# A change to a kernel

A Trainium2 kernel in raw Bass. Each change is traced through the code before it is run; then its result is given, and at the end why.

## The inputs

From the reference program:

~~~python
D_MODEL = 1024
BATCH = 1
SEQ = 256
DEPTH = 2
N_MIXERS = 2
N_MOBA = (DEPTH + 1) // 2
N_GDN = DEPTH // 2
MOBA_HEAD_DIM = 128
MOBA_HEADS = D_MODEL // MOBA_HEAD_DIM
MOBA_WIDTH = MOBA_HEADS * MOBA_HEAD_DIM
MOBA_BLOCK = 256
MOBA_TOP_K = 3
MOBA_Q_CHUNK = 64
MOBA_IN = 4 * MOBA_WIDTH
GDN_HEAD_DIM = 128
GDN_HEADS = D_MODEL // GDN_HEAD_DIM
GDN_WIDTH = GDN_HEADS * GDN_HEAD_DIM
GDN_CONV = 4
GDN_CHUNK = 64
GDN_IN = 4 * GDN_WIDTH + 2 * GDN_HEADS
DEEPNORM_ALPHA = (2.0 * DEPTH) ** 0.25
DEEPNORM_BETA = (8.0 * DEPTH) ** -0.25
LN_EPS = 1e-5
RMS_EPS = 1e-6
L2_EPS = 1e-6
ADA_INIT_SCALE = 0.1
NEG = -1e30
DEPTH_2 = 1
F32 = jnp.float32
EPS = 1e-6
MEM_LEN = 256
GRID_W = 64
CONV_W = 3
ML_HEADS = 4
ML_HEAD_DIM = 128
ML_WIDTH = ML_HEADS * ML_HEAD_DIM
ML_CHUNK = 64
NA_HEADS = 8
NA_HEAD_DIM = 64
NA_WIDTH = NA_HEADS * NA_HEAD_DIM
NA_WIN_ROWS_MAX = 8
NA_WIN_COLS = 16
XA_HEADS = 4
XA_HEAD_DIM = 128
XA_WIDTH = XA_HEADS * XA_HEAD_DIM
N_BRANCHES = 3
D_FF = 2816
def setup_inputs(seed=0):
    out = dict(first_inputs(seed))
    for name, value in second_inputs(seed + 1).items():
        if name != "x":
            out[name + "_2"] = value
    return out
def setup_inputs(seed=0):
    import zlib
    import numpy as np
    out = dict(_drawn_inputs(seed))
    spreads = {}
    factors = {'ln_g': 3.083,
     'gdn_norm_w': 25.836,
     'b_ml_igate_2': 64.0,
     'b_ml_conv_2': 21.582,
     'ml_norm_g_2': 19.131,
     'na_rpb_2': 28.637,
     'mem_norm_g_2': 8.0,
     'b_merge_gate_2': 8.0,
     'b_ffn_conv_2': 20.674,
     'ln_b': 4.091,
     'ffn_norm_g_2': 5.72}
    for name, (base, spread) in spreads.items():
        noise = np.random.default_rng([zlib.crc32(name.encode()), seed]).standard_normal(out[name].shape)
        drawn = base * np.exp(spread * noise) if base else spread * noise
        out[name] = __import__('jax').numpy.asarray(drawn.astype(out[name].dtype))
    for name, factor in factors.items():
        out[name] = (out[name] * factor).astype(out[name].dtype)
    return out
~~~

## The kernel

This version passes the check below. Parts that the changes do not touch are left out, as marked.

~~~python
from contextlib import ExitStack
import numpy as np
import concourse.bass as bass
from concourse import mybir
F32 = mybir.dt.float32
F32R = mybir.dt.float32r
ALU = mybir.AluOpType
ACT = mybir.ActivationFunctionType
X = mybir.AxisListType.X
P = 128
D = 1024
KT = D // P
S = 256
NEG = -1e30
DEPTH = 2
ALPHA = (2.0 * DEPTH) ** 0.25
LN_EPS = 1e-5
EPS = 1e-6
FF = 2816
# ... lines 20 to 26 stand in the diff
RAW = 4
ADA = 48
STAGES = [("moba_in", 32), ("moba_out", 8), ("gdn_in", 32), ("gdn_out", 8),
          ("mem_kv", 8), ("w_in", 32), ("merge", 24), ("branch", 12), ("w_out", 8), ("ffn_up", 44),
          ("ffn_down", FT)]
FIRST = {}
_n = 0
for _name, _count in STAGES:
    FIRST[_name] = _n
# ... lines 36 to 42 stand in the diff
LOADED["moba_in"] = MIXED - 2 * 12
STRIDE = {n: 8 if n == "moba_in" else 4 for n in FIRST}
STEP = {n: 2 if n == "moba_in" else 1 for n in FIRST}
COUNT = dict(STAGES)
def place(name, n):
    if name == "moba_in" and n < ROWS:
        return n
    if name == "moba_in" and n < 12:
        return OPENED[n - ROWS]
    if name == "moba_in" and n >= 28:
        return PLAIN + n - 28
    return LOADED[name] + STRIDE[name] * (n // GROUP) + STEP[name] * (n % GROUP)
PARAMS = [("c", 8), ("ada_b", 48), ("ln_g", 16), ("ln_b", 16), ("gdn_conv", 96), ("gdn_norm", 1),
          ("ml_conv", 24), ("ml_conv_b", 8), ("ml_norm", 4), ("mix_norm", 8), ("mem_norm", 8),
          ("merge_b", 24), ("ffn_norm", 8), ("ffn_conv", 66), ("ffn_conv_b", 22),
          ("a_log", 1), ("dt_bias", 1), ("b_ig", 1), ("b_fg", 1)]
PCOL = {}
_n = 0
for _name, _count in PARAMS:
    PCOL[_name] = _n
# ... lines 63 to 69 stand in the diff
    CCOL[_name] = _n
    _n += _count
NCONST = _n
ML_ROWS = 36
PAIRS = [("na", h) for h in range(0, 8, 2)] + [("xa", h) for h in range(0, 4, 2)]
def build(nc, io):
    ctx = ExitStack()
    with ctx:
        _program(nc, io, ctx)
def _program(nc, io, ctx):
    def sb(name, shape, dt=F32):
        return ctx.enter_context(nc.sbuf_tensor(name, shape, dt))
# ... lines 82 to 109 left out
    def sem(name):
        name = shared.get(name, name)
        if name not in sems:
            sems[name] = ctx.enter_context(nc.semaphore(name))
        return sems[name]
    def after(name, n):
        return sem(name), n + start.get(name, 0)
# ... lines 117 to 123 left out
    SPARE = (FT - KT) * S
    core_a = nc.alloc_sbuf_tensor_at("core_a", [P, SPARE], F32, offset=in_hi_end - 4 * SPARE)
    core_b = nc.alloc_sbuf_tensor_at("core_b", [P, SPARE], F32, offset=in_lo_end - 4 * SPARE)
# ... lines 127 to 139 left out
    cs_wide = sb("cs_wide", [P, KT, 32])[:]
# ... lines 141 to 146 left out
    ps = ctx.enter_context(nc.psum_tensor("ps", [P, 8, 512], F32))
    def area(at, *shape, of=work):
        v = of[:, at:at + int(np.prod(shape))]
        return v.rearrange("p (a b) -> p a b", a=shape[0]) if len(shape) == 2 else v
# ... lines 151 to 154 left out
    gdn_wg = area(0, KT, 40, of=late_tiles)
    ml_wg = area(320, KT, 64 + ML_ROWS, of=late_tiles)
    sq_of = {"ln0": proj[:, 24:32, :], "mem": sq, "ln1": sq, "mix": sq, "ffn": sq}
    h_t = area(2048, KT, S)
    vnat = [area(3072, 512, of=part) for part in (core_a, core_b)]
# ... lines 160 to 163 left out
    bias = [area(2048 + 512 * n, 2, S, of=part) for part in (core_a, core_b) for n in range(2)]
# ... lines 165 to 170 left out
    gsq = area(4096, 4, S)
    kv_flat = memkv[:].rearrange("p a b -> p (a b)")
    vnat_flat = mem_vnat[:].rearrange("p a b -> p (a b)")
    moba_vnat = area(0, 2, D, of=kv_flat)
    lg["moba"] = [area(512 * n, 2, S, of=vnat_flat) for n in range(2)]
    pt["moba"] = area(4096, 2, S)
    gated = [area(4608, S), area(4864, S)]
    HEADS, MATS, C = 8, 16, 64
    lt, aqk = area(0, MATS, P), area(2048, MATS, P)
    dec = [area(2048 + 512 * g, 4, P) for g in range(4)]
    kdg = area(0, MATS, P, of=kv_flat)
    qg = area(0, HEADS, P, of=vnat_flat)
# ... lines 183 to 188 stand in the diff
    tt_full = proj[:, 16:24, :].rearrange("p a (m c) -> p (a m) c", c=P)
    ct = area(0, MATS, C, of=core_b)
    pm = area(2048, MATS, C, of=core_a)
    u0, wn = ([area(1024 * n + 512 * p, 4, P) for p in range(2)] for n in range(2))
    s1, v1 = ([area(1024 * n + 512 * p, 4, P, of=core_b) for p in range(2)] for n in range(2))
    osq = [area(2048, 4, S, of=core_b), area(4096, 4, S)]
    ffn_size = area(3072, S)
    flat_proj = proj[:].rearrange("p a b -> p (a b)")
    ada_in = [area(2048 * n, PAIR * D, of=part) for n, part in
# ... lines 198 to 203 stand in the diff
    ident = consts[:, CCOL["ident"]:CCOL["ident"] + P]
    ones = consts[:, CCOL["one"]:CCOL["one"] + P]
    def pick(t, n):
        a = CCOL["pick"] + 15 - t
        return consts[:, a:a + n]
    def param(name, k=0, n=1, rows_=P):
        return params[0:rows_, PCOL[name] + k:PCOL[name] + k + n]
    def parity(n):
        return consts[:, CCOL["parity"] + n:CCOL["parity"] + n + 1]
    def strip(name, qt):
        a = CCOL[name] + P * (1 - qt)
        return consts[:, a:a + S]
    def half(bank, k):
        return ps[:, bank, k * S:(k + 1) * S]
    def flat(t):
        return t.rearrange("p a b -> p (a b)")
# ... lines 220 to 223 left out
    loaded, hi_done, lo_done, unit_done, taken = (sem(n) for n in
# ... lines 225 to 229 left out
    def _(sp):
        sp.dma_start(params[:], io["params"]).then_inc(sem("params_in"), 16)
        def load(g, src, i=None):
# ... lines 233 to 236 left out
            if i is not None or g >= 2:
                sp.wait_ge(sem(f"slot_in{(g - 2) % RAW}"), at * 16 + 16 * ((g - 2) // RAW + 1))
                sp.sem_inc(loaded, 1)
# ... lines 240 to 252 left out
        def landed(g):
            sp.wait_ge(sem(f"slot_in{g % RAW}"), 16 * (g // RAW + 1))
            sp.sem_inc(loaded, 1)
# ... lines 256 to 299 left out
        for g in (125, 126):
            sp.wait_ge(sem(f"slot_in{g % RAW}"), 16 * (g // RAW + 1))
            sp.sem_inc(loaded, 1)
# ... lines 303 to 308 left out
    def _(pe):
        def unit(u, tag=None, base=0, bank=None):
# ... lines 311 to 316 left out
            mm.then_inc(unit_done, 1)
# ... lines 318 to 342 left out
        def low_tiles(tag, base=0):
            for u in range(GROUP):
# ... lines 345 to 349 left out
                mm.then_inc(unit_done, 1)
# ... lines 351 to 388 left out
        def value_tile(k, bank, base=0):
            cols = slice((k % 2) * 512, (k % 2 + 1) * 512)
# ... lines 391 to 394 left out
            if k % 2:
                mm.then_inc(unit_done, 1)
# ... lines 397 to 403 left out
        def moba_attention(beside):
# ... lines 405 to 415 left out
            for h in range(8):
# ... lines 417 to 428 left out
                pe.wait_ge(taken, all_taken("moba_in", 28 + 4 * (h // 4)))
# ... lines 430 to 437 left out
        def pair_attention(pairs, beside):
# ... lines 439 to 455 left out
            def turned(i, e):
# ... lines 457 to 494 left out
            turned(0, 0)
            beside(2)
            turned(0, 1)
            beside(3)
            both_products(0)
            for i in range(1, len(pairs)):
# ... lines 501 to 503 left out
                turned(i, 0)
                beside(4 * i + 1)
                turned(i, 1)
# ... lines 507 to 516 left out
        def ada_products(p):
# ... lines 518 to 520 left out
            for k in range(KT):
                q = 32 * (k % 4)
                mm = pe.matmul(ps[q:q + 32, 4 + p % 2, 0:S], cs_wide[:, k, :], ada_in[p][:, k * S:(k + 1) * S],
# ... lines 524 to 533 left out
        def first_out(u):
            return half(u % GROUP, u // GROUP)
        def start_row(k, units):
            pe.wait_ge(lo_done, place("moba_in", k) + 1)
            pe.wait_ge(*after("in0_hi", k + 1))
            slot = k % GROUP
            for u in units:
                pe.matmul(first_out(u), w_hi[:, slot, u * P:(u + 1) * P], in_hi[:, k, :],
                          start=(k == 0 and u < GROUP), stop=False)
                pe.matmul(first_out(u), w_lo[:, slot, u * P:(u + 1) * P], in_hi[:, k, :], start=False, stop=False)
            pe.wait_ge(*after("in0_lo", k + 1))
            for u in units:
# ... lines 546 to 556 stand in the diff
        for k in range(KT - 1):
            ada_products(k + 1)
            start_row(k, bank_pairs[0])
            ada_columns(k + 1)
            start_row(k, [u for two in bank_pairs[1:] for u in two]).then_inc(unit_done, 1)
        for two in bank_pairs:
            start_row(KT - 1, two).then_inc(sem("first_banks"), 1)
        pe.sem_inc(unit_done, 1)
        for n in range(ROWS, 12):
            pe.wait_ge(lo_done, place("moba_in", n) + 1)
            pe.wait_ge(taken, GROUP + 2 * (n - ROWS + 1))
            unit(n % GROUP)
        project("moba_in", None, first_group=3, groups=3)
        def moba_values(n):
            b, j = divmod(n, GROUP)
            pe.wait_ge(lo_done, place("moba_in", 24 + n) + 1)
            if j == 0:
                pe.wait_ge(taken, all_taken("moba_in", 22 + 2 * b))
            value_piece(j, 2 * b)
        moba_values(0)
        pe.wait_ge(*after("consts_in", 16))
        pe.wait_ge(lo_done, MIXED)
        add_partitions(range(0, 1), "mod_gate")
# ... lines 580 to 583 left out
        opened = {7: (0, 1), 9: (2,), 12: (3,)}
# ... lines 585 to 597 left out
        def beside_moba(n):
            for k in value_tiles.get(n, ()):
                if k == 0:
                    pe.wait_ge(taken, all_taken("moba_in", 24))
                if k % 2 == 0:
                    pe.wait_ge(lo_done, place("moba_in", 28 + k // 2) + 1)
                value_tile(k, 2)
            for u in opened.get(n, ()):
                pe.wait_ge(lo_done, place("moba_out", u) + 1)
                pe.wait_ge(taken, all_taken("moba_in", 28 if u < 2 else 32))
# ... lines 608 to 615 left out
        for u in range(GROUP):
# ... lines 617 to 619 left out
            low_part(u, 7).then_inc(unit_done, 1)
        pe.wait_ge(*after("moba_out", 8))
        project_short("moba_out", None, base=8, first=4)
        def sum_total(out, tag, rest, name, summed=KT - 1, before_last=None):
            pe.wait_ge(*after(f"{tag}_total", summed - 1))
            pe.matmul(out, ones, stat[:, 0, :], start=True, stop=False)
            for k in range(summed, KT):
                if k == KT - 1 and before_last:
                    before_last()
                src, ready = rest(k)
# ... lines 630 to 635 left out
        def late_products(p):
            pe.wait_ge(sem("late_in"), 16 * 4)
            for k in range(KT):
                q = 32 * (k % 4)
                mm = pe.matmul(ps[q:q + 32, (6, 4)[p // 2], (p % 2) * S:(p % 2 + 1) * S], cs_wide[:, k, :],
# ... lines 641 to 669 left out
        def z_unit(n):
# ... lines 671 to 677 left out
            mm.then_inc(unit_done, 1)
# ... lines 679 to 700 left out
        def spread_decay():
            pe.wait_ge(*after("gdn_spread_rows", 4))
            for m in range(2):
                for g in range(4):
                    own = slice(32 * g, 32 * g + 8)
# ... lines 706 to 744 left out
        for b in range(4):
            r = slice(32 * b, 32 * b + 32)
# ... lines 747 to 753 left out
        z_unit(28)
        natural_k_again(2)
        natural_k_again(3)
        z_unit(29)
        gram_q(0)
        gram_q(1)
        def quarter(q):
            return slice(32 * q, 32 * q + 32)
        def low_half(b):
            return slice(C * b, C * b + 32)
        def high_half(b):
            return slice(C * b + 32, C * b + 64)
# ... lines 766 to 772 stand in the diff
                    mm = pe.matmul(ps[b, 4 + s, n * C:(n + 1) * C], tt[b, m, :], ident[b, b], start=True, stop=True)
            mm.then_inc(sem("gdn_tp"), 1)
        pe.wait_ge(*after("gdn_aqk", 1))
        z_unit(30)
        pe.wait_ge(*after("gdn_ct", 4))
        pe.wait_ge(taken, all_taken("gdn_in", 30))
        for s in range(2):
            pe.wait_ge(*after("gdn_t", s + 1))
            for m, n in mats(s):
                for b in (slice(0, C), slice(C, P)):
                    mm = pe.matmul(ps[b, s, n * C:(n + 1) * C], ct[b, m, :], tc[b, m, :], start=True, stop=True)
            mm.then_inc(sem("gdn_p"), 1)
        gram_q(2)
        for s in range(2):
            pe.wait_ge(*after("gdn_ps", s + 1))
            for m, n in mats(s):
                for b in (slice(0, C), slice(C, P)):
                    mm = pe.matmul(ps[b, 2 + 2 * s, n * C:(n + 1) * C], tt[b, m, :], pm[b, m, :], start=True, stop=True)
            mm.then_inc(sem("gdn_d"), 1)
            for m, n in mats(s):
                for b in (slice(0, C), slice(C, P)):
                    mm = pe.matmul(ps[b, 3 + 2 * s, n * C:(n + 1) * C], pm[b, m, :], tt[b, m, :], start=True, stop=True)
# ... lines 795 to 829 left out
        def heads(s):
            return [(q, slice(q * P, (q + 1) * P), 8 * s + 2 * q, 8 * s + 2 * q + 1) for q in range(4)]
        pe.wait_ge(taken, all_taken("gdn_in"))
        pe.wait_ge(*after("gdn_aqk", 4))
        pe.wait_ge(*after("gdn_vb", MATS))
# ... lines 835 to 880 left out
        def spread_roots(s):
            pe.wait_ge(*after("gdn_weighted", 2 * s + 2))
            pe.wait_ge(*after("gdn_rms", s + 1))
            for q in range(4):
                row = slice(32 * q, 32 * q + 1)
# ... lines 886 to 915 left out
        memory_pass(2).then_inc(unit_done, 1)
# ... lines 917 to 962 left out
        def unit_from(n):
# ... lines 964 to 969 left out
            mm.then_inc(unit_done, 1)
# ... lines 971 to 1019 left out
        for i in range(3):
# ... lines 1021 to 1024 left out
            for u in range(GROUP):
# ... lines 1026 to 1030 left out
                mm.then_inc(unit_done, 1)
# ... lines 1032 to 1056 left out
        def down(k, t):
            u = k % GROUP
            for c in range(2):
                cols = slice(c * 512, (c + 1) * 512)
# ... lines 1061 to 1067 left out
        for k in range(FT - GROUP):
            open_down(k)
            down(k, 0)
            down(k, 1).then_inc(unit_done, 1)
# ... lines 1072 to 1078 left out
    def _(act):
        act_in = [0]
        def link(ins):
            act_in[0] += 1
            ins.then_inc(sem("act_chain"), 1)
            act.wait_ge(*after("act_chain", act_in[0]))
        def high_part(r, u, i=None, stride=0):
            c = slice((r % PAIR) * UNIT * P, (r % PAIR + 1) * UNIT * P)
# ... lines 1087 to 1094 left out
        def high(name, n):
            if FIRST[name] + n >= GROUP:
                act.wait_ge(unit_done, FIRST[name] + n - GROUP + 1)
            high_part(place(name, n), n % GROUP)
        def project(name, evac, first_group=0, groups=None):
            first = FIRST[name]
            groups = COUNT[name] // GROUP if groups is None else groups
            with act.Fori(first_group, first_group + groups) as i:
                for u in range(GROUP):
                    act.wait_ge(unit_done, i * GROUP + (first + u + 1))
# ... lines 1105 to 1131 left out
        act.sem_inc(taken, GROUP)
        act.wait_ge(*after("params_in", 16))
        act.activation(cs[:], param("c", 0, 8), ACT.Silu).then_inc(sem("cs_ready"), 1)
        act.wait_ge(*after("cs_ready", 1))
        def copy_rows(k):
            act.wait_ge(sem("ada_rows"), k + 1)
            if k >= 2:
                act.wait_ge(sem("ada_columns"), k - 1)
            act.copy(ada_rows[k % 2], half(4 + k % 2, 0)).then_inc(sem("ada_copied"), 1)
        def first_input(k):
            act.wait_ge(*after("h0", k + 1))
            act.copy(in_hi[:, k, :], first_h[:, k, :]).then_inc(sem("in0_hi"), 1)
            act.activation(x_t[:, k, :], x_t[:, k, :], ACT.Copy, scale=ALPHA).then_inc(sem("x_alpha"), 1)
        copy_rows(0)
        act.wait_ge(sem("first_row_in"), 16)
# ... lines 1147 to 1153 stand in the diff
                high("moba_in", n)
            first_input(k + 1)
            for n in highs_behind.get(k, ()):
                high("moba_in", n)
        for u in range(GROUP):
# ... lines 1159 to 1168 stand in the diff
            act.copy(dst, half(n % GROUP if bank is None else bank, 0)).then_inc(taken, 1)
        def stream(name, n, dst):
            copy_out(name, n, dst)
            high(name, n + GROUP)
        def values_out(bank, dst):
            act.copy(dst[0], ps[:, bank, :]).then_inc(taken, 1)
            act.copy(dst[1], ps[:, bank + 1, :]).then_inc(taken, 3)
        def moba_attention(finish, beside, round_next):
            for h in range(9):
                if h < 8:
                    act.wait_ge(*after("moba_max", h + 1))
                    for qt in range(2):
# ... lines 1181 to 1188 left out
                if h < 8:
# ... lines 1190 to 1193 left out
                    act.copy(flat(pt["moba"])[:, 0:3 * P], ps[:, 6, 0:3 * P]).then_inc(sem("moba_pt"), 1)
                    round_next(2 * h)
        def pair_attention(pairs, finish, gate, round_next):
# ... lines 1197 to 1203 left out
            def turned_out(i, e):
# ... lines 1205 to 1209 left out
                act.copy(flat(pair_pt[e]), ps[:, 6, :]).then_inc(sem(f"{name}_pt"), 1)
# ... lines 1211 to 1245 left out
        act.wait_ge(taken, all_taken("moba_in", 24))
        act.activation(proj[:, 16:24, :], proj[:, 16:24, :], ACT.Silu).then_inc(sem("moba_z"), 1)
        root_table()
        def natural_v(b):
            act.wait_ge(unit_done, FIRST["moba_in"] + 28 + 4 * b)
            values_out(2 * b, [moba_vnat[:, t, b * 512:(b + 1) * 512] for t in range(2)])
        def beside_moba(n):
            if n in (1, 3, 5):
                high("moba_out", n // 2)
# ... lines 1255 to 1261 left out
        def after_pt(n):
            if n == 8:
                high("moba_out", 3)
        for n in range(28, 32):
            high("moba_in", n)
# ... lines 1267 to 1271 left out
        for n in range(KT):
            high("moba_out", n + GROUP)
# ... lines 1274 to 1304 left out
        for n in range(16, 24):
            act.wait_ge(unit_done, FIRST["gdn_in"] + n + 1)
            evac_conv(n // GROUP, n % GROUP)
            high("gdn_in", n + GROUP)
# ... lines 1309 to 1327 left out
        def z_out(n):
            act.wait_ge(unit_done, FIRST["gdn_in"] + n + 1)
            act.copy(proj[:, n, :], half(n % 2 if n < 30 else 6, 0)).then_inc(taken, 1)
            if n < 28:
                high("gdn_in", n + GROUP)
# ... lines 1333 to 1336 left out
        def decay(g):
            act.wait_ge(*after("gdn_diff", g + 1))
            act.activation(flat(dec[g]), flat(dec[g]), ACT.Exp).then_inc(sem("gdn_dec"), 1)
# ... lines 1340 to 1367 left out
        act.wait_ge(*after("gdn_zero", 1))
        act.wait_ge(*after("gdn_lt", 4))
        for b in range(4):
            c = slice(32 * (b % 2) + 16, 32 * (b % 2) + 32)
            r = slice(32 * b, 32 * b + 32)
            act.activation(ct[r, :, c], lt[r, :, 32 * b + 16:32 * b + 32], ACT.Copy, scale=parity(2)[r, :]
# ... lines 1374 to 1383 left out
        def low_half(b):
            return slice(C * b, C * b + 32)
        def high_half(b):
            return slice(C * b + 32, C * b + 64)
        def mats(s):
            return slice(8 * s, 8 * s + 8)
        def blocks(bank, n=C):
            return ps[:, bank, 0:8 * n].rearrange("p (m c) -> p m c", c=n)
        for s in range(2):
            act.wait_ge(*after("gdn_tp", s + 1))
            act.copy(tc[:, mats(s), :], blocks(4 + s)).then_inc(sem("gdn_t"), 1)
        z_out(30)
# ... lines 1396 to 1402 stand in the diff
        high("gdn_out", 1)
        z_out(31)
        for s in range(2):
            act.wait_ge(*after("gdn_p", 2 + s + 1))
            for b in range(2):
                ins = act.copy(pm[high_half(b), mats(s), 0:32], blocks(s, 32)[high_half(b), :, :])
            ins.then_inc(sem("gdn_ps"), 1)
        for s in range(2):
            act.wait_ge(*after("gdn_d", 2 + s + 1))
            act.mul(tc[high_half(0), mats(s), 0:32], blocks(2 + 2 * s, 32)[high_half(0), :, :], -1.0
                    ).then_inc(sem("gdn_t"), 1)
# ... lines 1414 to 1416 left out
        high("gdn_out", 2)
        for s in range(2):
# ... lines 1419 to 1423 left out
            act.mul(flat(wn[s]), ps[:, (7, 1)[s], :], -1.0).then_inc(sem("gdn_ws"), 1)
        high("gdn_out", 3)
        act.activation(proj[:, 24:32, :], proj[:, 24:32, :], ACT.Silu).then_inc(sem("gdn_silu"), 1)
        root_table()
        def output_squares(s, q):
            act.wait_ge(*after("gdn_ot", 2 * s + q + 1))
            act.activation(flat(osq[s][:, 2 * q:2 * q + 2, :]), ps[:, 2 + 2 * s + q, :], ACT.Square
# ... lines 1431 to 1450 left out
        for n in range(KT):
            high("gdn_out", n + GROUP)
# ... lines 1453 to 1459 left out
        def key_out(n):
            act.wait_ge(unit_done, FIRST["mem_kv"] + n + 1)
            act.copy(memkv[:, n, :], half(n, 0)).then_inc(taken, 1)
            high("mem_kv", n + GROUP)
# ... lines 1464 to 1466 left out
        for k in range(KT + 1):
# ... lines 1468 to 1471 left out
            if k >= 1:
                act.wait_ge(*after("ln1_x", k))
                if k == 7:
                    act.wait_ge(unit_done, FIRST["mem_kv"] + 5)
# ... lines 1476 to 1479 left out
        for n in range(4, 8):
            for k in (2 * n - 8, 2 * n - 7):
                square("mix", x_t, k)
            act.wait_ge(unit_done, FIRST["mem_kv"] + n + 1)
            high("mem_kv", n + GROUP)
        values_out(0, [mem_vnat[:, t, :] for t in range(2)])
        high("w_in", 4)
        high("w_in", 5)
# ... lines 1488 to 1491 left out
        high("w_in", 6)
        high("w_in", 7)
# ... lines 1494 to 1497 left out
        for n in range(GROUP, 2 * GROUP):
            copy_out("w_in", n, proj[:, n, :], last_bank(n))
            high("w_in", n + GROUP)
# ... lines 1501 to 1504 left out
        for n in range(8, 16):
            if n < 12:
                act.wait_ge(unit_done, FIRST["w_in"] + n + 1)
                high("w_in", n + GROUP)
# ... lines 1509 to 1525 left out
        def ml_exp(h):
            act.wait_ge(*after("ml_diff", h + 1))
            act.activation(flat(eb[h % 2]), flat(eb[h % 2]), ACT.Exp).then_inc(sem("ml_exp"), 1)
        def ml_stream(n):
            if 24 <= n < 28:
                act.wait_ge(unit_done, FIRST["w_in"] + n + 1)
                high("w_in", n + GROUP)
                if n == 27:
                    values_out(0, vnat)
            else:
                copy_out("w_in", n, proj[:, n, :], last_bank(n))
                if n != 30:
                    high("w_in", n + GROUP)
        ml_exp(0)
        for h in range(4):
# ... lines 1541 to 1547 left out
            act.copy(flat(pt["ml"]), ps[:, 7, :]).then_inc(sem("ml_pt"), 1)
            if h < 3:
                ml_stream(22 + 3 * h)
            else:
                high("w_in", 30 + GROUP)
# ... lines 1553 to 1556 left out
        inverse_root(flat(gsq), flat(ps[:, 6:8, :]), eps_col(EPS), 1.0 / P, "ml_root")
# ... lines 1558 to 1563 left out
        def gate(n):
            act.wait_ge(unit_done, FIRST["merge"] + n + 1)
# ... lines 1566 to 1580 left out
        pair_attention(PAIRS, finish, gate, lambda n: high("merge", n + GROUP))
# ... lines 1582 to 1589 left out
        for n in range(COUNT["branch"]):
            high("branch", n + GROUP)
# ... lines 1592 to 1595 left out
        for n in range(KT):
            high("w_out", n + GROUP)
# ... lines 1598 to 1605 left out
        def ffn(i, base):
            first = FIRST["ffn_up"] + GROUP * base
            for m in range(2):
                for u in (2 * m, 2 * m + 1):
                    act.wait_ge(unit_done, i * GROUP + (first + u + 1))
# ... lines 1611 to 1627 left out
        act.wait_ge(unit_done, FIRST["ffn_down"])
# ... lines 1629 to 1632 left out
        for n in range(FT - GROUP):
            high("ffn_down", n + GROUP)
# ... lines 1635 to 1651 left out
    def _(dve):
        count = [0]
        def link(ins):
            count[0] += 1
            ins.then_inc(sem("dve_chain"), 1)
            dve.wait_ge(*after("dve_chain", count[0]))
        def unit_at(r, i=None, stride=0):
            c = slice((r % PAIR) * UNIT * P, (r % PAIR + 1) * UNIT * P)
# ... lines 1660 to 1670 left out
            low_part(unit_at(LOADED[name] + STRIDE[name] + STEP[name] * u, i, STRIDE[name]), u)
        def project(name, before=None, first_group=0, groups=None):
            groups = COUNT[name] // GROUP if groups is None else groups
            with dve.Fori(first_group, first_group + groups) as i:
                for u in range(GROUP):
                    if before:
                        before(i, u)
                    low_in_loop(name, i, u)
        def split(tag, tiles, src, base=0):
            for k in range(tiles):
                dve.wait_ge(*after(f"{tag}_hi", k + 1))
                dve.tensor_tensor(in_lo[:, base + k, :], src(k), in_hi[:, base + k, :].bitcast(F32), ALU.subtract
# ... lines 1683 to 1688 stand in the diff
        link(dve.memset(cs_wide, 0.0))
        dve.sem_inc(sem("conv_free"), GROUP)
        dve.wait_ge(*after("params_in", 16))
        scale_b = param("ada_b", KT, KT)
        link(dve.tensor_scalar(scale_b, scale_b, 1.0, None, ALU.add))
        dve.wait_ge(*after("cs_ready", 1))
        dve.tensor_copy(cs_wide[:, :, 0:1], cs[:].rearrange("p (a b) -> p a b", b=1)).then_inc(sem("cs_wide"), 1)
        dve.memset(rows[:], 0.0)
        flat_mod = mod[:].rearrange("p a b -> p (a b)")
        def modulation(at, chunks, column, one_plus=None):
            link(dve.tensor_tensor(flat_mod[:, KT * at:KT * (at + chunks)], ps[:, 7, column:column + KT * chunks],
                                   param("ada_b", KT * at, KT * chunks), ALU.add))
# ... lines 1701 to 1707 left out
        for k in range(KT):
# ... lines 1709 to 1714 left out
            dve.tensor_scalar(first_h[:, k, :], x_t[:, k, :], mod[:, 0, 8 + k:9 + k], mod[:, 0, k:k + 1], ALU.mult, ALU.add
                              ).then_inc(sem("h0"), 1)
            for n in lows_ahead.get(k, ()):
                low("moba_in", n)
            dve.wait_ge(*after("in0_hi", k + 1))
            dve.tensor_tensor(in_lo[:, k, :], first_h[:, k, :], in_hi[:, k, :].bitcast(F32), ALU.subtract
                              ).then_inc(sem("in0_lo"), 1)
            for n in lows_behind.get(k, ()):
                low("moba_in", n)
        dve.wait_ge(*after("acc_zero", 1))
        def rest(k, r):
            dve.wait_ge(loaded, r // PAIR + 1)
# ... lines 1727 to 1740 stand in the diff
                dve.wait_ge(hi_done, i * GROUP + (12 + u + 1))
                low_part(unit_at(MIXED + 2 * u, i, 8), u)
                r = MIXED + 2 * u + 1
                dve.wait_ge(loaded, i * (8 // PAIR) + (r // PAIR + 1))
                dve.wait_ge(lo_done, i * 8 + r)
                a = acc[:, bass.ds(i // 2 + 1, 1), :].rearrange("p a b -> p (a b)")
                dve.scalar_tensor_tensor(a, unit_at(r, i, 8), cs[:, bass.ds((i % 2) * GROUP + u, 1)], a,
                                         ALU.mult, ALU.add).then_inc(lo_done, 1)
        def pair_attention(pairs, logits, finish, beside):
            def maximum(i, e):
                name, h = pairs[i]
                dve.wait_ge(*after(f"{name}_scores", h + e + 1))
# ... lines 1753 to 1773 left out
            for t in range(2):
                two = proj[:, 2 * t:2 * t + 2, :]
                dve.tensor_tensor(two, two, gsq[:, 2 * t:2 * t + 2, :], ALU.mult).then_inc(sem("ml_rms"), 1)
# ... lines 1777 to 1812 left out
        dve.sem_inc(sem("mod_read"), 1)
        for n in range(28, 31):
            low("moba_in", n)
# ... lines 1816 to 1820 left out
        def moba_head(h):
# ... lines 1822 to 1849 left out
            if h == 0:
                low("moba_in", 31)
# ... lines 1852 to 1856 left out
        def residual(name, n, gate=None, unit=None):
            y = half(n % GROUP, 0)
            dve.wait_ge(unit_done, FIRST[name] + (n if unit is None else unit) + 1)
# ... lines 1860 to 1883 left out
        modulation(3, 2, KT, one_plus=4)
# ... lines 1885 to 1926 left out
        def low_half(b):
            return slice(C * b, C * b + 32)
        def high_half(b):
            return slice(C * b + 32, C * b + 64)
        def mats(s):
            return slice(8 * s, 8 * s + 8)
# ... lines 1933 to 1945 left out
            diff(g)
        dve.tensor_tensor(kcol[:, 0, 0:8], gcol[:, 32:40], gcol[:, 0:8], ALU.subtract).then_inc(sem("gdn_kx"), 1)
        dve.tensor_copy(kcol[:, 0, 8:16], gcol[:, 8:16]).then_inc(sem("gdn_kx"), 1)
        dve.wait_ge(*after("gdn_root", 1))
        link(dve.tensor_tensor(kcol[:, 2, :], kcol[:, 2, :], gcol[:, 16:32], ALU.mult))
        for g in range(4):
            dve.wait_ge(*after("gdn_gk", g + 1))
            dve.wait_ge(*after("gdn_dec", g + 1))
            for j in range(4):
                at = (j % 2) * 8 + 2 * g + j // 2
                ins = dve.scalar_tensor_tensor(lt[:, 4 * g + j, :], ps[:, (6, 7, 4, 5)[g], j * P:(j + 1) * P],
# ... lines 1957 to 1963 stand in the diff
        dve.wait_ge(sem("gdn_corner"), 1)
        def square16(v):
            return v[:, 0:256].rearrange("p (i j) -> p i j", i=16)
        def diagonal(v, n, a, b, w):
            return v.rearrange("p (n r) -> p n r", n=n)[:, :, a * 16:b * 16].rearrange(
                "p n (i j) -> p n i j", j=16)[:, :, :, 0:w]
        link(dve.tensor_scalar(square16(corner), gathered[:, :, 0:16], parity(0), None, ALU.mult))
        link(dve.scalar_tensor_tensor(square16(corner), gathered[:, :, 16:32], parity(1), square16(corner), ALU.mult, ALU.add))
        link(dve.tensor_copy(diagonal(inverse, 4, 1, 2, 1), diagonal(corner, 4, 1, 2, 1)))
        for c in (2, 3):
            t = product[:, 0:4 * c * c].rearrange("p (n j i) -> p n j i", n=4, j=c)
# ... lines 1975 to 1989 left out
            for b in range(n):
                x = inverse[:, b * r + 16 * w:b * r + 32 * w].rearrange("p (i j) -> p i j", j=16)[:, :, w:2 * w]
                ins = dve.tensor_tensor(t[:, b], x.rearrange("p c (o i) -> p c o i", o=1).to_broadcast([P, w, w, w]),
                                        m[:, b].rearrange("p (o c) j -> p o j c", o=1).to_broadcast([P, w, w, w]), ALU.mult)
            link(ins)
            for b in range(n):
                x = inverse[:, b * r + 16 * w:b * r + 32 * w].rearrange("p (i j) -> p i j", j=16)[:, :, 0:w]
                ins = dve.tensor_reduce(x, t[:, b], X, ALU.add)
            link(ins)
        merge(4)
        low("gdn_in", 29)
# ... lines 2001 to 2011 stand in the diff
                              ).then_inc(sem("gdn_aqk"), 1)
        low("gdn_in", 30)
        masked_q(0)
        masked_q(1)
        dve.wait_ge(*after("gdn_natv", 4))
        link(dve.memset(tt_full, 0.0))
        low("gdn_in", 31)
        for s in range(2):
            dve.wait_ge(*after("gdn_d", s + 1))
            dve.wait_ge(*after("gdn_t", 2))
            dve.tensor_tensor(tc[:, mats(s), :], tc[:, mats(s), :], blocks(2 + 2 * s), ALU.subtract).then_inc(sem("gdn_t"), 1)
        masked_q(2)
        for s in range(2):
            dve.wait_ge(*after("gdn_dt", s + 1))
            for b in range(4):
                r, c = slice(32 * b, 32 * b + 32), slice(32 * (b % 2), 32 * (b % 2) + 32)
                ins = dve.tensor_tensor(tt_full[r, mats(s), 32 * b:32 * b + 32], tt[r, mats(s), c],
# ... lines 2029 to 2047 left out
        for s in range(2):
            dve.wait_ge(*after("gdn_s1", s + 1))
            dve.tensor_copy(flat(s1[s]), ps[:, 4 + s, :]).then_inc(sem("gdn_s1s"), 1)
# ... lines 2051 to 2063 left out
        def gate_output(t):
            two = proj[:, 2 * t:2 * t + 2, :]
            dve.wait_ge(*after("gdn_weighted", t + 1))
            dve.wait_ge(*after("gdn_gated_bc", t + 1))
            dve.tensor_tensor(two, two, ps[:, 2 * t:2 * t + 2, 0:S], ALU.mult).then_inc(sem("gdn_gated"), 1)
# ... lines 2069 to 2102 left out
        for k in range(KT):
            if k in (2, 5):
                low("mem_kv", 6 + k // 3)
            if k == 6:
                dve.wait_ge(unit_done, FIRST["mem_kv"] + 5)
# ... lines 2108 to 2118 left out
        for u in range(GROUP):
            dve.wait_ge(unit_done, FIRST["w_in"] + u + 1)
# ... lines 2121 to 2156 left out
        dve.sem_inc(sem("ml_cols_taken"), 1)
# ... lines 2158 to 2204 left out
        def logits(name, h):
            out, scores = flat(pair_lg[h % 2]), ps[:, 4 + h % 2, :]
            if name == "na":
                dve.wait_ge(*after("na_bias", h + 1))
                ins = dve.scalar_tensor_tensor(out, scores, 64.0 ** -0.5, flat(bias[h % 4]), ALU.mult, ALU.add)
# ... lines 2210 to 2219 left out
        for n in range(COUNT["branch"]):
            b, u = divmod(n, GROUP)
            dve.wait_ge(unit_done, first + n + 1)
# ... lines 2223 to 2235 left out
            else:
                dve.sem_inc(sem("merged"), 1)
# ... lines 2238 to 2250 left out
        dve.sem_inc(sem("ffn_pair_free"), 2)
        def ffn(i, base, weights_first=False):
# ... lines 2253 to 2256 left out
            for m in range(2):
                dve.wait_ge(unit_done, i * GROUP + (first + 2 * m + 1))
# ... lines 2259 to 2315 left out
    def _(pool):
# ... lines 2317 to 2326 left out
                ins.then_inc(sem(f"{tag}_total"), 1)
        pool.wait_ge(sem("gate_w_hi"), 2)
        for w, hi, lo in ((gdn_wg, gdn_wg_hi, gdn_wg_lo), (ml_wg, ml_wg_hi, ml_wg_lo)):
            pool.tensor_tensor(lo[:], w, hi[:].bitcast(F32), ALU.subtract).then_inc(sem("gate_w_lo"), 1)
        pool.wait_ge(*after("moba_scores", 8))
        for p in (1, 2):
            pool.dma_start(late_in[p], io["ada_late"][p]).then_inc(sem("late_in"), 16)
        pool.wait_ge(*after("moba_pv", 8))
        pool.dma_start(late_in[0], io["ada_late"][0]).then_inc(sem("late_in"), 16)
        pool.wait_ge(*after("moba_out", 8))
        pool.dma_start(late_in[3], io["ada_late"][3]).then_inc(sem("late_in"), 16)
        pool.wait_ge(*after("consts_in", 16))
# ... lines 2339 to 2347 stand in the diff
            pool.wait_ge(*after("gdn_qe", g + 1))
            two = qg[:, 2 * g:2 * g + 2, :]
            pool.tensor_tensor(two, two, proj[:, 2 * g:2 * g + 2, P:S], ALU.mult).then_inc(sem("gdn_qg"), 1)
        pool.wait_ge(*after("gdn_gq", 4))
        pool.dma_start(proj[:, 8:16, :], io["mem_t"]).then_inc(sem("mem_in"), 16)
        total("mem", sq, lambda k: after("mem_sq", k + 1))
        pool.wait_ge(*after("mem_sumsq", 1))
        total("ln1", x_t, lambda k: (taken, all_taken("gdn_out", k + 1)), KT - 3)
        pool.wait_ge(*after("ln1_sum", 1))
        total("mix", sq, lambda k: after("mix_sq", k + 1))
        pool.wait_ge(unit_done, FIRST["mem_kv"] + 8)
        mask = consts[:, CCOL["colmask"]:CCOL["colmask"] + S].rearrange("p (a b) -> p a b", a=1).to_broadcast([P, 2, S])
# ... lines 2360 to 2363 left out
                pool.dma_start(bias[e % 4], io["na_bias"][e]).then_inc(sem(f"na_bias_in{e % 4}"), 16)
            for e in (h, h + 1):
                pool.wait_ge(*after(f"na_bias_in{e % 4}", 16 * (e // 4 + 1)))
                if e == 0:
                    pool.wait_ge(*after("in5_lo", KT))
                pool.tensor_tensor(bias[e % 4], bias[e % 4], mask, ALU.add).then_inc(sem("na_bias"), 1)
        total("ffn", sq, lambda k: after("ffn_sq", k + 1))
        pool.wait_ge(*after("ffn_root", 2))
        pool.wait_ge(*after("in8_lo", KT))
        for k in range(KT):
            pool.wait_ge(taken, all_taken("ffn_up", 8 + k))
            pool.tensor_tensor(x_t[:, k, :], x_t[:, k, :], ffn_size, ALU.mult).then_inc(sem("x_seed"), 1)
# ... lines 2376 to 2381 stand in the diff
        "one": one,
        "back": np.hstack([NEG * one, np.where(j >= i, 0.0, NEG), zero]),
# ... lines 2384 to 2390 stand in the diff
    ok = (c[None, :] >= start[:, None]) & (c[None, :] < start[:, None] + w)
    out["colmask"] = np.tile(np.where(ok, 0.0, NEG), (2, 4))
    return np.ascontiguousarray(np.hstack([out[n] for n, _ in CONSTS]).astype(np.float32))
def _pairs(blocks):
    u = blocks.shape[0]
    return np.ascontiguousarray(blocks.reshape(u // PAIR, PAIR * UNIT, P, P).transpose(0, 2, 1, 3)
                                .reshape(u // PAIR, P, PAIR * UNIT * P))
def _rows_of(blocks):
    return blocks.transpose(0, 2, 1, 3).reshape(-1, P, UNIT * P)
def _paired(units):
    return np.ascontiguousarray(units.reshape(-1, PAIR, P, UNIT * P).transpose(0, 2, 1, 3).reshape(-1, P, PAIR * UNIT * P))
# ... lines 2402 to 2416 left out
def kernel(**inputs):
    import concourse.bacc as bacc
    from concourse.bass_utils import run_bass_kernel_spmd
    t = {k: np.asarray(v) for k, v in inputs.items()}
    a = {}
    w_in = t["w_in_2"][0]
    gdn = t["gdn_w_in"][0]
    moba = t["moba_w_in"][0]
    moba_in = np.concatenate([_rows_of(_by_output(np.concatenate([moba[:, :2048], moba[:, 3072:]], 1))),
                              _by_token(moba[:, 2048:3072])])
    moba_out = _rows_of(_by_output(t["moba_w_out"][0]))
    ada = t["ada_w"].reshape(2, KT, P, 3, KT, P)
    a["ada_first"] = np.ascontiguousarray(ada[0, :, :, 0:2].transpose(3, 1, 0, 2, 4).reshape(KT, P, PAIR * D))
# ... lines 2430 to 2437 stand in the diff
                                         .reshape(4, P, PAIR * D))
    a["moba_out"] = _paired(moba_out)
    a["gdn_in"] = _pairs(_by_output(gdn[:, :4096]))
    a["gdn_out"] = _pairs(_by_output(t["gdn_w_out"][0]))
    w = t["w_mem_kv_2"][0]
    a["mem_kv"] = _paired(np.concatenate([_rows_of(_by_output(w[:, :512])), _by_token(w[:, 512:])]))
    by_output = lambda *at: _rows_of(_by_output(np.concatenate([w_in[:, b:e] for b, e in at], 1)))
    a["w_in"] = _paired(np.concatenate([by_output((0, 1024)), _by_token(w_in[:, 1024:1536]),
                                        by_output((1536, 2048), (2064, 3088)), _by_token(w_in[:, 3088:3600]),
                                        by_output((3600, 4112))]))
    a["merge"] = _pairs(_by_output(w_in[:, 4112:]))
# ... lines 2449 to 2453 left out
    a["ffn_up"] = _pairs(np.stack([up[:FT], up[FT:]], 1).reshape(2 * FT, KT, P, P))
# ... lines 2455 to 2467 left out
    q = np.arange(S)
# ... lines 2469 to 2490 left out
~~~

## The check

Each version is built for the chip and then run in the instruction-level simulator with its race detector on. The run must end, and the outputs must be finite and agree with the reference within bounds. A version can fail by a data race, a semaphore race, a deadlock, NaN or inf, wrong values, a read of memory that it has not written, or a refusal by the build. The simulator fills memory that was never written with NaN and refuses most reads of bytes that still belong to an earlier tile.

## Change 1, to the kernel above

~~~diff
--- before.py
+++ after.py
@@ -20,7 +20,7 @@
 FT = FF // P
 UNIT = 8
 FFN_IN = FT - KT
-WARM = 2
+WARM = 7
 MEM_IN = FT - KT
 GROUP = 4
 PAIR = 2
@@ -36,7 +36,7 @@
     _n += _count
 UNITS = _n
 ROWS = 8
-OPENED = (8, 10, 14, 16)
+OPENED = (8, 9, 12, 13)
 MIXED = 20
 PLAIN = MIXED + 2 * 16
 LOADED = {n: f + 24 for n, f in FIRST.items()}
@@ -63,7 +63,7 @@
     _n += _count
 NPARAM = _n
 CONSTS = [("ident", P), ("one", P), ("neg", 3 * P), ("back", 3 * P), ("upper", P), ("colmask", S),
-          ("pick", 31), ("parity", 4)]
+          ("pick", 31), ("parity", 6)]
 CCOL = {}
 _n = 0
 for _name, _count in CONSTS:
@@ -183,6 +183,7 @@
     vb = area(0, MATS, P, of=core_a)
     qsq = [area(2048, 4, S, of=core_b), area(0, 4, S, of=core_b)]
     gathered, product = area(2048, MATS, 32, of=core_b), area(2560, 512, of=core_b)
+    turned = area(2560, MATS, 32, of=core_b)
     corner, inverse = area(3072, 272, of=core_b), area(3072, 272, of=core_a)
     middle = area(3344, 64, of=core_a)
     tc, tt = area(4096, MATS, C), area(1024, MATS, C, of=core_b)
@@ -198,6 +199,7 @@
               ((0, work), (1, work), (0, kv_flat), (0, core_a), (0, core_b), (0, flat_proj), (1, flat_proj), (2, flat_proj))]
     late_in = [area(0, PAIR * D, of=kv_flat)] + [area(PAIR * D * n, PAIR * D, of=flat_proj) for n in range(3)]
     late_rows = vnat_flat
+    idle = area(0, S, of=vnat_flat)
     gain = area(4096, D)
     dump = area(0, D)
     y_nat = proj[:, 0:KT, :].rearrange("p (t a) b -> p t (a b)", t=2)
@@ -546,11 +548,14 @@
                 mm = pe.matmul(first_out(u), w_hi[:, slot, u * P:(u + 1) * P], in_lo[:, k, :],
                                start=False, stop=(k == KT - 1 and u >= GROUP))
             return mm
-        pe.wait_ge(sem("cs_wide"), 1)
         def warm(n):
             for _ in range(n):
-                pe.matmul(ps[0:32, 7, S:2 * S], cs_wide[:, 0, :], flat(cs_wide), start=True, stop=True)
+                pe.matmul(ps[0:32, 7, S:2 * S], idle[:, 0:32], idle, start=True, stop=True)
+        pe.wait_ge(sem("dve_chain"), 1)
+        warm(5)
+        pe.wait_ge(sem("cs_wide"), 1)
         ada_products(0)
+        warm(2)
         ada_columns(0)
         warm(WARM)
         bank_pairs = [(u, u + GROUP) for u in range(GROUP)]
@@ -766,7 +771,7 @@
         def mats(s):
             return [(m, m - 8 * s) for m in range(8 * s, 8 * s + 8)]
         pe.wait_ge(*after("gdn_kdg", MATS))
-        pe.wait_ge(*after("gdn_scattered", 4))
+        pe.wait_ge(*after("gdn_scattered", 2))
         for s in range(2):
             for m, n in mats(s):
                 for b in (slice(0, C), slice(C, P)):
@@ -1147,7 +1152,7 @@
         act.copy(w_hi[:, 0, :], raw[:, 0, 0:UNIT * P]).then_inc(hi_done, 1)
         first_input(0)
         highs_ahead = {0: (1,), 3: (4,)}
-        highs_behind = {1: (2, 3), 3: (5,), 5: (6, 7), 6: (8,)}
+        highs_behind = {1: (2, 3), 3: (5,), 5: (6, 7), 6: (8, 9, 10)}
         for k in range(KT - 1):
             copy_rows(k + 1)
             for n in highs_ahead.get(k, ()):
@@ -1159,10 +1164,7 @@
             act.wait_ge(sem("first_banks"), u + 1)
             for n in (u, u + GROUP):
                 act.copy(proj[:, n, :], half(u, n // GROUP)).then_inc(taken, 1)
-            if u == 1:
-                high("moba_in", 9)
-        for n in (10, 11):
-            high("moba_in", n)
+        high("moba_in", 11)
         project("moba_in", plain(proj), first_group=2, groups=4)
         def copy_out(name, n, dst, bank=None):
             act.wait_ge(unit_done, FIRST[name] + n + 1)
@@ -1396,7 +1398,7 @@
         for s in range(2):
             act.wait_ge(*after("gdn_p", s + 1))
             act.copy(pm[:, mats(s), :], blocks(s)).then_inc(sem("gdn_ps"), 1)
-        act.wait_ge(*after("gdn_scattered", 4))
+        act.wait_ge(*after("gdn_scattered", 2))
         for n in range(2):
             act.activation(qsq[n], proj[:, 4 * n:4 * n + 4, :], ACT.Square).then_inc(sem("gdn_qsq"), 1)
         high("gdn_out", 0)
@@ -1683,6 +1685,7 @@
                                   ).then_inc(sem(f"{tag}_lo"), 1)
         def h_tile(k):
             return h_t[:, k, :]
+        link(dve.memset(idle, 0.0))
         link(dve.memset(small[:, 1, 14:15], EPS))
         link(dve.memset(small[:, 1, 15:16], LN_EPS))
         link(dve.memset(small[:, 1, 12:13], 1.0))
@@ -1727,14 +1730,12 @@
             dve.wait_ge(lo_done, r)
             dve.scalar_tensor_tensor(acc[:, 0, :], unit_at(r), cs[:, k:k + 1], acc[:, 0, :], ALU.mult, ALU.add
                                      ).then_inc(lo_done, 1)
-        rest(0, 9)
         low("moba_in", 9)
-        for k, r in ((1, 11), (2, 12), (3, 13)):
+        for k, r in ((0, 10), (1, 11)):
             rest(k, r)
         low("moba_in", 10)
-        rest(4, 15)
         low("moba_in", 11)
-        for k, r in ((5, 17), (6, 18), (7, 19)):
+        for k, r in ((2, 14), (3, 15), (4, 16), (5, 17), (6, 18), (7, 19)):
             rest(k, r)
         with dve.Fori(0, 4) as i:
             for u in range(GROUP):
@@ -1957,7 +1958,7 @@
                                                kcol[:, 2, at:at + 1], dec[g][:, j, :], ALU.mult, ALU.mult)
             ins.then_inc(sem("gdn_lt"), 1)
         low("gdn_in", 28)
-        dve.wait_ge(*after("gdn_zero", 4))
+        dve.wait_ge(*after("gdn_zero", 3))
         dve.wait_ge(*after("gdn_packed", 1))
         dve.transpose(gathered[:].rearrange("p c (h m) -> p c h m", h=2),
                       ps[:, 2, :].rearrange("p (m h c) -> p c h m", m=16, h=2)).then_inc(sem("gdn_corner"), 1)
@@ -2001,11 +2002,11 @@
         merge(8)
         dve.tensor_scalar(gathered[:, :, 0:16], square16(inverse), parity(2), None, ALU.mult)
         link(dve.tensor_scalar(gathered[:, :, 16:32], square16(inverse), parity(3), None, ALU.mult))
-        dve.wait_ge(*after("gdn_zero", 2))
-        for b in range(4):
-            r = slice(32 * b, 32 * b + 32)
-            dve.transpose(tt[r, :, 32 * (b % 2):32 * (b % 2) + 32].rearrange("p m (h c) -> p c h m", h=2),
-                          gathered[r].rearrange("p c (h m) -> p c h m", h=2)).then_inc(sem("gdn_scattered"), 1)
+        link(dve.transpose(turned.rearrange("p m (h c) -> p c h m", h=2),
+                           gathered[:].rearrange("p c (h m) -> p c h m", h=2)))
+        for c in range(2):
+            dve.tensor_scalar(tt[:, :, 32 * c:32 * c + 32], turned, parity(4 + c), None, ALU.mult
+                              ).then_inc(sem("gdn_scattered"), 1)
         def masked_q(g):
             dve.wait_ge(*after("gdn_gq", g + 1))
             dve.tensor_tensor(flat(aqk[:, 4 * g:4 * g + 4, :]), ps[:, (6, 7, 7, 7)[g], :], flat(dec[g]), ALU.mult
@@ -2339,9 +2340,8 @@
         total("ln0", x_t, lambda k: (taken, all_taken("moba_out", k + 1)))
         pool.wait_ge(taken, all_taken("moba_out"))
         pool.memset(ct, 0.0).then_inc(sem("gdn_zero"), 1)
-        pool.memset(tt, 0.0).then_inc(sem("gdn_zero"), 1)
         pool.memset(inverse, 0.0).then_inc(sem("gdn_zero"), 1)
-        pool.wait_ge(*after("gdn_zero", 3))
+        pool.wait_ge(*after("gdn_zero", 2))
         pool.memset(inverse.rearrange("p (d s) -> p d s", s=17)[:, :, 0:1], 1.0).then_inc(sem("gdn_zero"), 1)
         for g in range(4):
             pool.wait_ge(*after("gdn_silu", 2 + g // 2 + 1))
@@ -2376,6 +2376,7 @@
 def _constants():
     i, j = np.meshgrid(np.arange(P), np.arange(P), indexing="ij")
     one, zero = np.ones((P, P)), np.zeros((P, P))
+    upper_half = np.where(np.arange(P) % 64 < 32, 1.0, 0.0)
     even = np.where(np.arange(P) % 32 < 16, 1.0, 0.0)
     out = {
         "ident": np.eye(P),
@@ -2384,7 +2385,7 @@
         "neg": np.hstack([zero, np.where(j <= i, 0.0, NEG), NEG * one]),
         "pick": np.tile(np.arange(31) == 15, (P, 1)),
         "upper": np.where(j >= i, 0.0, NEG),
-        "parity": np.stack([-even, even - 1.0, even, 1.0 - even], 1),
+        "parity": np.stack([-even, even - 1.0, even, 1.0 - even, upper_half, 1.0 - upper_half], 1),
     }
     c, w = np.arange(64), 16
     start = np.clip(c - w // 2, 0, 64 - w)
@@ -2430,8 +2431,7 @@
     rest = np.concatenate([ada[b, :, :, c].reshape(KT, P, D) for b, c in ((0, 2), (1, 0), (1, 1))])
     first = _by_output(moba[:, :ROWS * P])
     a["moba_first"] = _paired(np.ascontiguousarray(first.transpose(1, 2, 0, 3)).reshape(KT, P, ROWS * P))
-    opened = [moba_in[8], rest[0], moba_in[9], rest[1], rest[2], rest[3],
-              moba_in[10], rest[4], moba_in[11], rest[5], rest[6], rest[7]]
+    opened = [moba_in[8], moba_in[9], rest[0], rest[1], moba_in[10], moba_in[11], *rest[2:8]]
     a["mixed"] = _paired(np.concatenate([np.stack(opened), np.stack([moba_in[12:28], rest[8:]], 1).reshape(32, P, D)]))
     a["moba_last"] = _paired(moba_in[28:])
     a["ada_late"] = np.ascontiguousarray(ada[1, :, :, 2].reshape(KT, P, 4, PAIR, P).transpose(2, 1, 0, 3, 4)
~~~

### Trace

Step 1, the hunks.
- `WARM` goes 2 to 7. `OPENED` becomes (8, 9, 12, 13).
- `parity` goes 4 to 6 columns.
- `turned` is new at core_b 2560..3072. `idle` is new at `vnat_flat` 0..256.
- The PE start gains `warm(5)` behind `dve_chain`, and `warm(2)` before `ada_columns(0)`. The operands become `idle`; the output stays in bank 7, partitions 0..31.
- The waits on `gdn_scattered` go 4 to 2 on PE and ACT.
- ACT raises highs 9 and 10 into `highs_behind[6]`; 11 follows the bank copies.
- DVE gains the `idle` memset and a new order of rest rows. The wait on `gdn_zero` goes 4 to 3.
- The four quadrant transposes into `tt` become one transpose into `turned` and two masked copies.
- Pool loses the `tt` memset, and its own wait goes 3 to 2.
- The host gains `upper_half`, two parity columns and a new `opened` order.

Step 2, host rows against `place`. The mixed stream starts at row 8. The new list gives row 8 = moba 8, 9 = moba 9, 10 = rest 0, 11 = rest 1, 12 = moba 10, 13 = moba 11, 14..19 = rest 2..7. `OPENED` names 8, 9, 12, 13. DVE calls `rest` with (0,10), (1,11), (2,14) through (7,19). All twelve match, and `cs[:, k:k+1]` keeps its k. The tail, `moba_in[12:28]` with `rest[8:]`, is 16 and 16 as before.

Step 3, the `lo_done` count on DVE. Low 8 lies in an unprinted table, which the diff leaves alone. Then low 9 is row 9 (count 10), rests 10 and 11 (12), lows 12 and 13 (14), rests 14..19 (20). Each `rest` waits `lo_done, r`, which is exactly its predecessor count. PE waits `place + 1` = 9, 10, 13, 14, which the same sequence meets. The later loop starts from `MIXED` = 20, and `hi_done` starts at 12, both unchanged.

Step 4, can ACT stall in `highs_behind[6]`? High 9 waits `unit_done` 9-4+1 = 6, and high 10 waits 7. `start_row` increments once for each k of 0..6, so 7 arrives after k = 6. That row needs the eighth ada row copied, and `copy_rows(7)` precedes these highs on ACT. w_hi slot 2 is last read at k = 6, so waiting for 7 is the right guard. High 11 waits 8, which is the `sem_inc` after the last row; that row needs `in0_hi` 8, issued by `first_input(7)` before the highs.

Step 5, could the loader close a cycle? High 10 is row 12, pair 6, so `loaded` must reach 7. `load(g)` announces pair g-2, so `load(8)` may be needed. With four raw slots that load reuses pair 4, rows 8 and 9, and needs `lo_done` 10. Low 9 needs high 9, which ACT issues before high 10. DVE reaches low 9 after its k = 7 trip, whose inputs include `ada_columns(7)` and `in0_hi` 8; neither waits for high 10. It also passes `acc_zero`, whose producer is not printed. The loader's exact waits are not printed either. The printed chain has no back edge.

Step 6, the warm matmuls. Does anyone write `idle` first? `link(dve.memset(idle, 0.0))` is the first link in the printed DVE stream, and PE waits `dve_chain` 1. The increment sits on the memset itself, so it means completion; later links come only from DVE and wait for each other. The operands are fp32 from SBUF, [128,32] by [128,256], and the output fits in bank 7. `vnat_flat` holds 1024 floats, so 256 fit. The next writer, `lg["moba"]`, comes after moba scores, behind these PE reads in order.

Step 7, bank 7 flags and collisions. `start=True` clears has_written for quadrant 0 of the bank, as the Trainium skill's PSUM page says. The new two-matmul call stands before `ada_columns(0)`, so it cuts no printed sum. The call after the columns existed already and clears bits again at the same point. Could DVE be reading modulation columns in bank 7 while seven matmuls run? The PSUM page calls a write and a read of one bank and quadrant a collision. The deciding waits in `ada_columns` and the DVE trip are not printed. The unordered pair, if there is one, already exists with two warm matmuls, which follow the columns immediately; extending the burst adds length, not a new pair. This stays a residual risk.

Step 8, the transpose. `gathered` viewed as [P,16,2,16] feeds `turned` as (c stride 1, h stride 16, m stride 32), also [P,16,2,16]. Each c is one 32-wide block per quadrant, so a 128-partition instruction does what four quadrant ones did; the Trainium skill's VectorE page describes independent 32×32 blocks. The first transpose into `gathered` uses the same full-partition form.

Step 9, masks. The old code put quadrant b into columns 32*(b%2). `upper_half` is 1 for p%64 < 32, so b = 0, 2 go to c = 0; its complement sends b = 1, 3 to c = 1. Together the copies write all 64 columns of all 16 matrices, zeros included, so the removed memset leaves no unwritten bytes. `turned` is finite, so multiplication by zero gives zero.

Step 10, aliases. `turned` shares 2560..3072 with `product`. Its last use in `merge(8)` is closed by a link, and the gathered writes are followed by one too. Is the first gathered `tensor_scalar` finished, though only the second is linked? DVE completes in order, and the old transposes had that same producer pair to rely on; the link on the second covers the first through the FIFO. The transpose is linked before the copies read `turned`. ACT overwrites 2048..3072 with `qsq[0]` only after `gdn_scattered` 2, and both copies increment on completion. `tt` is at 1024..2048, disjoint.

Step 11, the `gdn_zero` count. The increments are ct 1, inverse 2, diagonal 3. ACT waits 1 for ct, Pool waits 2 before the diagonal, DVE waits 3. That wait also carries `all_taken("moba_out")` to DVE's first write of `tt`, so older readers of core_b stay ordered. The `shared` and `start` tables are not printed; an offset there built on the old totals of 4 would break a later wait, and this cannot be checked.

Step 12, space. consts goes from 1443 to 1445 floats, 5772 to 5780 bytes, within the same 32-byte multiple, 5792. The host stack supplies six columns.

Step 13, weighing. No printed line gives a fault. The riskiest new access is ACT's `qsq[0]` write over `turned`, closed by `act.wait_ge(*after("gdn_scattered", 2))`. What remains is unseen semaphore offsets and loader waits. The forecast is a pass.

Verdict before the run: it passes the check (chance of passing: 84 in 100).

### Result

The version failed with a semaphore race.

~~~text
SemaphoreRace: PE (I-1051) increments semaphore 103:unit_multiplied from 7 to 8 and is not ordered after Activation (I-6360)'s wait for it >= 7, which can be met by PE (I-1014) (incremented it to 7) and also by this update: on hardware the wait may pass after either.
~~~

## Trying a fix

PE's I-1014 raises `unit_done` to 7: the eighth-row loop's last increment, on row k = 6's final matmul. I-1051 is `pe.sem_inc(unit_done, 1)`, which raises it to 8. Activation's I-6360 is the wait of `high("moba_in", 10)`: 10 - 4 + 1 = 7. The sequencer can run the plain increment while row 6's last matmul is in flight, so neither that wait nor the seventh increment precedes it. Formerly high 10 came after ACT's wait for `first_banks` 4, which already implied row 6 finished; moving it into `highs_behind[6]` exposed the gap. The repair can order 8 after 7. A PE wait for 7 before the `sem_inc` does so and keeps the early highs. High 9's wait for 6 was covered already; high 11 still follows `first_banks` 4.

~~~diff
--- before.py
+++ after.py
@@ -567,4 +567,5 @@
         for two in bank_pairs:
             start_row(KT - 1, two).then_inc(sem("first_banks"), 1)
+        pe.wait_ge(unit_done, KT - 1)
         pe.sem_inc(unit_done, 1)
         for n in range(ROWS, 12):
~~~

The seven counted increments all stand earlier on PE and need nothing from the code behind the new wait, so it cannot deadlock. The eighth increment is then ordered after the seventh, and later `unit_done` increments follow it on PE. No count or space total changes. High 11 keeps its bank guard. The remaining risk is a second fault hidden by this one, in the loader order or the new transpose. Chance of passing: 85 in 100.

The patched version passed the check.

The run confirms the added order between the two increments; the patched version was not run on a chip. It cures the fault and gives up no overlap: the unit after the `sem_inc` waits for `taken` 6, which row 7's first bank pair already precedes. A count of 8 still does not show row 7 finished, so high 11 rests on `first_banks` 4. "eighth-row loop" is false: `range(KT - 1)` makes seven trips.

## Why change 1 failed

An increment that a `>=` wait did not count is safe when it is ordered after the wait, or after the increments that the wait counted. The Trainium skill's PSUM page gives the reason why `pe.sem_inc(unit_done, 1)` stood in neither order: the sequencer waits for dispatch, not completion. On hardware, ACT could overwrite `w_hi` slot 2 while row 6 reads it (not run).

The trace in hindsight. Step 4 went wrong. It counted correctly but concluded that "waiting for 7 is the right guard" and named the eighth increment "the `sem_inc` after the last row" without asking whether that one could meet the wait for 7. The printed `pe.sem_inc(unit_done, 1)` is attached to no matmul, and the diff moves high 10 ahead of `first_banks` 4; both were enough to show it. Step 5 looked at the same move only for a deadlock. Step 13's "No printed line gives a fault." is false for the same reason.

Step 7 set the warm burst against bank 7 aside by pointing at the older pair, which is no proof for a chip; it rightly kept this as a residual risk. The patched version passed with the burst unchanged.

To carry over. When a semaphore wait is moved ahead of another wait that had already implied its value, list every increment that can reach that value, and check that each one which the wait does not count is ordered after the wait or after the counted ones. A bare `sem_inc` after matmuls is not ordered behind their completion increments by its place alone.
